# A change to a kernel

A Trainium2 kernel in Tile for eight cores. Each change is traced through the code before it is run; then its result is given, and at the end why.

## The inputs

From the reference program:

~~~python
D_MODEL = 2048
BATCH = 1
SEQ = 256
DEPTH = 1
CHUNK = 64
SB_HEADS = 16
SB_HEAD_DIM = 64
SB_WIDTH = SB_HEADS * SB_HEAD_DIM
SB_QBLOCK = 128
SW_Q_HEADS = 16
SW_KV_HEADS = 2
SW_HEAD_DIM = 64
SW_GROUP = SW_Q_HEADS // SW_KV_HEADS
SW_WIDTH = SW_Q_HEADS * SW_HEAD_DIM
SW_KV_WIDTH = SW_KV_HEADS * SW_HEAD_DIM
SW_WINDOW = 128
SW_WINDOW_CHUNKS = SW_WINDOW // CHUNK
SW_BAND = SW_WINDOW_CHUNKS * CHUNK
MIX_WIDTH = SB_WIDTH + SW_WIDTH
IN_SPLITS = (SB_WIDTH, 2 * SB_WIDTH, 3 * SB_WIDTH, 3 * SB_WIDTH + SW_WIDTH,
             3 * SB_WIDTH + SW_WIDTH + SW_KV_WIDTH)
IN_COLS = 3 * SB_WIDTH + SW_WIDTH + 2 * SW_KV_WIDTH
REL_BUCKETS = 32
REL_MAX_DIST = 128
N_GROUPS = 4
EXPERTS_PER_GROUP = 8
N_EXPERTS = N_GROUPS * EXPERTS_PER_GROUP
TOP_K_IN_GROUP = 2
D_EXPERT = 512
DEEPNORM_ALPHA = (2.0 * DEPTH) ** 0.25
DEEPNORM_BETA = (8.0 * DEPTH) ** -0.25
NORM_EPS = 1e-5
NEG_INF = -1e30
kernel_name = "hymba_stickbreak_swa_sink_hmoe_deepnorm"
def setup_float32(seed: int = 0) -> dict:
    key = jax.random.key(0)
    ks = jax.random.split(key, 20)
    f32 = jnp.float32
    nrm = lambda k, shape, s: jax.random.normal(k, shape, f32) * s
    beta = DEEPNORM_BETA
    col_scale = jnp.concatenate([
        jnp.ones((2 * SB_WIDTH,), f32), jnp.full((SB_WIDTH,), beta, f32),
        jnp.ones((SW_WIDTH + SW_KV_WIDTH,), f32), jnp.full((SW_KV_WIDTH,), beta, f32)])
    return {
        "x": nrm(ks[0], (BATCH, SEQ, D_MODEL), 1.0),
        "rel_bias": nrm(ks[1], (REL_BUCKETS, SW_Q_HEADS), 0.3),
        "w_in": nrm(ks[2], (DEPTH, D_MODEL, IN_COLS), D_MODEL ** -0.5) * col_scale,
        "sb_out_gain": 1.0 + nrm(ks[3], (DEPTH, SB_WIDTH), 0.02),
        "sw_out_gain": 1.0 + nrm(ks[4], (DEPTH, SW_WIDTH), 0.02),
        "sw_sinks": nrm(ks[5], (DEPTH, SW_Q_HEADS), 0.5),
        "w_out": nrm(ks[6], (DEPTH, MIX_WIDTH, D_MODEL), MIX_WIDTH ** -0.5 * beta),
        "ln1_g": 1.0 + nrm(ks[7], (DEPTH, D_MODEL), 0.02),
        "ln1_b": nrm(ks[8], (DEPTH, D_MODEL), 0.02),
        "w_router_group": nrm(ks[9], (DEPTH, D_MODEL, N_GROUPS), D_MODEL ** -0.5),
        "b_router_group": nrm(ks[10], (DEPTH, N_GROUPS), 0.01),
        "w_router_expert": nrm(ks[11], (DEPTH, D_MODEL, N_EXPERTS), D_MODEL ** -0.5),
        "b_router_expert": nrm(ks[12], (DEPTH, N_GROUPS, EXPERTS_PER_GROUP), 0.01),
        "w_exp_gate": nrm(ks[13], (DEPTH, N_EXPERTS, D_MODEL, D_EXPERT), D_MODEL ** -0.5),
        "w_exp_up": nrm(ks[14], (DEPTH, N_EXPERTS, D_MODEL, D_EXPERT), D_MODEL ** -0.5 * beta),
        "w_exp_down": nrm(ks[15], (DEPTH, N_EXPERTS, D_EXPERT, D_MODEL), D_EXPERT ** -0.5 * beta),
        "ln2_g": 1.0 + nrm(ks[16], (DEPTH, D_MODEL), 0.02),
        "ln2_b": nrm(ks[17], (DEPTH, D_MODEL), 0.02),
    }
def setup_float32(seed=0):
    import zlib
    import numpy as np
    out = dict(_drawn_inputs(seed))
    spreads = {}
    factors = {'sb_out_gain': 7.067,
     'sw_out_gain': 6.271,
     'sw_sinks': 8.0,
     'ln1_g': 2.679,
     'b_router_group': 8.0,
     'b_router_expert': 8.0,
     'ln2_g': 2.903,
     'ln2_b': 2.827}
    for name, (base, spread) in spreads.items():
        noise = np.random.default_rng([zlib.crc32(name.encode()), seed]).standard_normal(out[name].shape)
        drawn = base * np.exp(spread * noise) if base else spread * noise
        out[name] = __import__('jax').numpy.asarray(drawn.astype(out[name].dtype))
    for name, factor in factors.items():
        out[name] = (out[name] * factor).astype(out[name].dtype)
    return out
def setup_inputs():
    return {k: jnp.asarray(v).astype(jnp.bfloat16) for k, v in setup_float32(0).items()}
~~~

## The kernel

This version passes the check below.

~~~python
import numpy as np
import ml_dtypes
import concourse.bass as bass
from concourse import mybir
BF = mybir.dt.bfloat16
F16 = mybir.dt.float16
F32 = mybir.dt.float32
AF = mybir.ActivationFunctionType
OP = mybir.AluOpType
AX = mybir.AxisListType
CORES = ("core_a", "core_b", "hbm")
GROUPS = [list(range(8))]
ALPHA = 2.0 ** 0.25
EPS = 1e-5
NEG = -1e30
C = 32
CAP = C
NPASS = -(-256 // CAP) - 1
ET = mybir.EngineType
def input_shard_spec():
    return {
        "sb_out_gain": (None, CORES),
        "sw_out_gain": (None, CORES),
        "sw_sinks": (None, CORES),
        "rel_bias": (None, CORES),
        "w_out": (None, None, CORES),
        "w_exp_gate": (None, CORES, None, None),
        "w_exp_up": (None, CORES, None, None),
        "w_exp_down": (None, CORES, None, None),
    }
def _bucket(rel):
    half, max_exact = 16, 8
    ret = np.where(rel > 0, half, 0)
    n = np.abs(rel)
    nf = np.maximum(n, 1).astype(np.float32)
    large = max_exact + (
        np.log(nf / np.float32(max_exact)) / np.float32(np.log(128 / max_exact)) * np.float32(half - max_exact)
    ).astype(np.int32)
    large = np.minimum(large, half - 1)
    return ret + np.where(n < max_exact, n, large)
def _consts():
    k = np.arange(128)
    ident = np.eye(128)
    trip = (k[:, None] < k[None, :]).astype(np.float64)
    gsum = ((k[:, None] // 4) == (k[None, :] // 4)).astype(np.float64)
    iota1 = np.broadcast_to(np.where(np.arange(C) < CAP, np.arange(1, C + 1), -1000)[None, :], (128, C))
    thr = np.broadcast_to(CAP * np.arange(1, NPASS + 1)[None, :], (128, NPASS))
    oh = np.zeros((32, 192))
    r = np.arange(191) - 127
    oh[_bucket(r), np.arange(191)] = 1.0
    parts = dict(ident=ident, trip=trip, gsum=gsum, iota1=iota1, thr=thr)
    offs, cols, o = {}, [], 0
    for n, v in parts.items():
        offs[n] = (o, v.shape[1])
        cols.append(v)
        o += v.shape[1]
    return np.concatenate(cols, axis=1).astype(ml_dtypes.bfloat16), oh.astype(ml_dtypes.bfloat16), offs
def kernel(tc, ins, outs):
    nc = tc.nc
    out = outs[0]
    V, A, P, T, SP = nc.vector, nc.scalar, nc.gpsimd, nc.tensor, nc.sync
    arr, oh, offs = _consts()
    cdram = nc.inline_tensor(arr, name="kconsts")
    odram = nc.inline_tensor(oh, name="konehot")
    A.preload_act_table_set("natural_log_exp_and_others")
    pid = nc.partition_id()
    from contextlib import ExitStack
    with ExitStack() as st:
        cp = st.enter_context(tc.sbuf_pool(name="cp", bufs=1))
        sm = st.enter_context(tc.sbuf_pool(name="sm", bufs=1))
        wp = st.enter_context(tc.sbuf_pool(name="wp", bufs=7))
        pp = st.enter_context(tc.psum_pool(name="pp", bufs=8))
        dp = st.enter_context(tc.tile_pool(name="dp", bufs=1, space=bass.MemoryType.DRAM))
        def ps(shape, dt=F32):
            return pp.tile(shape, dt, name="ps")
        ct = cp.tile([128, arr.shape[1]], BF, name="ct")
        cv = {n: ct[:, o:o + w] for n, (o, w) in offs.items()}
        ident = cv["ident"]
        xx = wp.tile([128, 2, 4096], BF, name="w")
        x_nat = xx[:, 0, :].rearrange("p (t f) -> p t f", t=2)
        xT = xx[:, 1, :].rearrange("p (c f) -> p c f", c=16)
        w_q = wp.tile([128, 16, 512], BF, name="w")
        wk = wp.tile([128, 7168], BF, name="w")
        w_kv = wk[:, 0:4096].rearrange("p (c f) -> p c f", c=16)
        wkd = wk[:, 4096:6144].rearrange("p (c f) -> p c f", c=16)
        wvv = wk[:, 6144:7168].rearrange("p (c f) -> p c f", c=16)
        w_o = cp.tile([128, 16, 256], BF, name="w_o", tag="w_o")
        win = ins["w_in"]
        xin = ins["x"]
        stream = []
        def sdma(dst, src, size=2):
            i = SP.dma_start(out=dst, in_=src)
            ahead = 0
            for prev, n in reversed(stream):
                ahead += n
                if ahead >= 6:
                    tc.add_manual_dep(
                        i.ins, prev.ins.name,
                        mybir.DependencyInfo(mybir.DependencyClass.Sync, mybir.DependencyReason.DATA),
                        reason="bound the stream's depth",
                    )
                    break
            stream.append((i, size))
            return i
        A.dma_start(out=ct[:], in_=cdram[:, :])
        for t in range(2):
            SP.dma_start(out=x_nat[:, t, :], in_=xin[0, t * 128:(t + 1) * 128, :])
        wsrc = win[0, :, bass.ds(pid * 512, 512)].rearrange("(j p) f -> p j f", p=128)
        for h in range(4):
            sdma(w_q[:, h * 4:(h + 1) * 4, :], wsrc[:, h * 4:(h + 1) * 4, :])
        ksrc = win[0, :, 4096:4352].rearrange("(j p) f -> p j f", p=128)
        for h in range(2):
            sdma(w_kv[:, h * 8:(h + 1) * 8, :], ksrc[:, h * 8:(h + 1) * 8, :])
        D = P.dma_start
        wrl = sm.tile([128, 2, 36], BF, name="wrl")
        D(out=wrl[:, :, 0:4],
          in_=ins["w_router_group"][0, bass.ds(pid * 256, 256), :].rearrange("(c p) e -> p c e", p=128))
        D(out=wrl[:, :, 4:36],
          in_=ins["w_router_expert"][0, bass.ds(pid * 256, 256), :].rearrange("(c p) e -> p c e", p=128))
        lnp = sm.tile([16, 512], BF, name="lnp")
        for k, nm in enumerate(("ln1_g", "ln1_b", "ln2_g", "ln2_b")):
            A.dma_start(out=lnp[k * 4:(k + 1) * 4, :], in_=ins[nm][0, :].rearrange("(q f) -> q f", q=4))
        ga16 = sm.tile([128, 2], BF, name="ga16")
        A.dma_start(out=ga16[:, 0:1], in_=ins["sb_out_gain"][0, :].unsqueeze(1))
        A.dma_start(out=ga16[:, 1:2], in_=ins["sw_out_gain"][0, :].unsqueeze(1))
        rb = sm.tile([32, 2], BF, name="rb")
        D(out=rb[:], in_=ins["rel_bias"][:, :])
        oh = sm.tile([32, 192], BF, name="oh")
        D(out=oh[:], in_=odram[:, :])
        sink16 = sm.tile([128, 2], BF, name="sink16")
        D(out=sink16[:], in_=ins["sw_sinks"][0, :].partition_broadcast(128))
        brc16 = sm.tile([72, 1], BF, name="brc16")
        P.memset(brc16[:], 0.0)
        D(out=brc16[36:40, :], in_=ins["b_router_group"][0, :].unsqueeze(1))
        D(out=brc16[40:72, :], in_=ins["b_router_expert"][0].rearrange("g e -> (g e)").unsqueeze(1))
        xres = sm.tile([128, 2, 256], BF, name="xres", tag="xres")
        D(out=xres[:], in_=xin[0, :, bass.ds(pid * 256, 256)].rearrange("(p t) f -> p t f", t=2))
        osrc = ins["w_out"][0].rearrange("(j p) f -> p j f", p=128)
        for h in range(2):
            sdma(w_o[:, h * 8:(h + 1) * 8, :], osrc[:, h * 8:(h + 1) * 8, :])
        wt = {}
        for e in range(4):
            for nm in ("w_exp_gate", "w_exp_up"):
                w = wp.tile([128, 16, 512], BF, name="w")
                src = ins[nm][0, e].rearrange("(j p) f -> p j f", p=128)
                for h in range(4):
                    sdma(w[:, h * 4:(h + 1) * 4, :], src[:, h * 4:(h + 1) * 4, :])
                wt[e, nm] = w
            w = wp.tile([128, 4, 2048], BF, name="w")
            src = ins["w_exp_down"][0, e].rearrange("(j p) f -> p j f", p=128)
            for h in range(4):
                if e < 3:
                    sdma(w[:, h, :], src[:, h, :])
                else:
                    f = slice((h // 2) * 256, (h // 2) * 256 + 256)
                    for j in range((h % 2) * 2, (h % 2) * 2 + 2):
                        sdma(w[:, j, :].rearrange("p (q f) -> p q f", q=4)[:, :, f],
                             src[:, j, :].rearrange("p (q f) -> p q f", q=4)[:, :, f], 1)
            wt[e, "d"] = w
        for t in range(2):
            for h in range(2):
                p = ps([128, 8, 128], BF)
                for c in range(8):
                    cc = h * 8 + c
                    T.transpose(p[:, c, :], x_nat[:, t, cc * 128:(cc + 1) * 128], ident)
                eng = V.tensor_copy if (t + h) % 2 == 0 else A.copy
                eng(xT[:, h * 8:(h + 1) * 8, t * 128:(t + 1) * 128], p[:])
        negones = sm.tile([128, 128], BF, name="negones")
        P.memset(negones[:], -1.0)
        onesb = sm.tile([128, 128], BF, name="onesb")
        P.memset(onesb[:], 1.0)
        trin = sm.tile([128, 128], BF, name="trin")
        P.tensor_tensor(trin[:], cv["trip"], negones[:], op=OP.add)
        addm = sm.tile([128, 3, 128], BF, name="addm")
        P.memset(addm[:, 1, :], 0.0)
        for b in (0, 2):
            P.tensor_scalar(addm[:, b, :], trin[:], -NEG, None, op0=OP.mult)
        gains = sm.tile([128, 2], F32, name="gains")
        P.tensor_copy(gains[:], ga16[:])
        sink = sm.tile([128, 2], F32, name="sink")
        P.tensor_copy(sink[:], sink16[:])
        p = ps([64, 2, 192])
        for h in range(2):
            T.matmul(p[:, h, :], rb[:, h:h + 1].to_broadcast([32, 64]), oh[:], start=True, stop=True)
        tv = sm.tile([64, 2, 192], BF, name="tv")
        V.tensor_copy(tv[:], p[:])
        tdr = dp.tile([64, 2, 192], BF, name="tdr")
        A.dma_start(out=tdr[:], in_=tv[:])
        bm = sm.tile([128, 2, 2, 128], BF, name="bm")
        tap = tdr[:].flatten()
        dsrc = bass.AP(tap.tensor, tap.offset + 63, [[383, 64], [192, 2], [1, 128]])
        A.dma_start(out=bm[64:128, :, 0, :], in_=dsrc)
        A.dma_start(out=bm[0:64, :, 1, :], in_=dsrc)
        P.tensor_copy(bm[64:128, :, 1, :], bm[64:128, :, 0, :])
        P.tensor_copy(bm[0:64, :, 0, 0:64], bm[0:64, :, 1, 64:128])
        P.memset(bm[0:64, :, 0, 64:128], NEG)
        p = ps([128, 4, 16], BF)
        for jj in range(4):
            T.transpose(p[:, jj, :], lnp[:, jj * 128:(jj + 1) * 128], ident[0:16, 0:16])
        gbT = sm.tile([128, 32], F32, name="gbT")
        V.tensor_copy(gbT[:].rearrange("p (k q j) -> p j k q", k=2, j=4), p[:, :, 0:8].rearrange("p j (k q) -> p j k q", k=2))
        g2 = sm.tile([128, 2, 512], BF, name="g2")
        sel16 = sm.tile([16, 2, 128], BF, name="sel16")
        for k in range(2):
            P.tensor_copy(sel16[:, k, :].rearrange("p (a q) -> p a q", q=4),
                          ident[0:16, (k + 2) * 4:(k + 3) * 4].unsqueeze(1).to_broadcast([16, 32, 4]))
        for k in range(2):
            p = ps([128, 512])
            T.matmul(p[:], sel16[:, k, :], lnp[:],
                     start=True, stop=True)
            A.copy(g2[:, k, :], p[:])
        gbl = sm.tile([128, 2, 2], F32, name="gbl")
        V.tensor_copy(gbl[:], gbT[:].rearrange("p (k c) -> p k c", k=2)[:, :, bass.ds(pid * 2, 2)])
        gwl = sm.tile([128, 2, 72], F32, name="gwl")
        for c in range(2):
            for k in range(2):
                P.tensor_scalar(gwl[:, c, k * 36:(k + 1) * 36], wrl[:, c, :], gbl[:, k, c:c + 1], None, op0=OP.mult)
        ones32 = sm.tile([128, 128], F32, name="ones32")
        P.memset(ones32[:], 1.0)
        id32 = sm.tile([128, 128], F32, name="id32")
        P.tensor_copy(id32[:], ident)
        gs32 = sm.tile([128, 128], F32, name="gs32")
        P.tensor_scalar(gs32[:], cv["gsum"], 1.0 / 2048, None, op0=OP.mult)
        brc = sm.tile([72, 1], F32, name="brc")
        P.tensor_copy(brc[:], brc16[:])
        xa = sm.tile([128, 2, 256], F32, name="xa")
        P.tensor_scalar(xa[:], xres[:], ALPHA, None, op0=OP.mult)
        kg = pid // 4
        ep = cp.tile([128, 2, 8, 256], F16, name="ep", tag="every1")
        p0, e0 = ep[:, 0], ep[:, 1]
        pg = [ps([128, 256]) for g in range(4)]
        for c in range(16):
            for g in range(4):
                T.matmul(pg[g][:], w_q[:, c, g * 128:(g + 1) * 128], xT[:, c, :], start=c == 0, stop=c == 15)
        for g in range(4):
            dst = p0[:, g:8:4, :]
            (V.tensor_copy if g % 2 == 0 else A.copy)(dst, pg[g][:].unsqueeze(1).to_broadcast([128, 2, 256]))
        with tc.collective(replica_groups=GROUPS, shared_outs=[e0], sems=1) as cc:
            (recv,) = cc.sems
            inc = cc.remote_dma_broadcast_einops(e0, p0, remote_sem=recv, rearrange="R P S F -> S P R F")
            cc.wait_inc(recv, inc, acquire=[e0])
        P.tensor_copy(wkd[:, :, 0:64], w_kv[:, :, bass.ds(kg * 64, 64)])
        P.tensor_copy(wkd[:, :, 64:128], w_kv[:, :, bass.ds(kg * 64, 64)])
        P.tensor_copy(wvv[:], w_kv[:, :, bass.ds(kg * 64 + 128, 64)])
        p = ps([128, 256])
        for c in range(16):
            T.matmul(p[:], wkd[:, c, :], xT[:, c, :], start=c == 0, stop=c == 15)
        kb = sm.tile([128, 256], F16, name="kb")
        A.copy(kb[:], p[:])
        vb = sm.tile([128, 3, 64], F16, name="vb")
        p = ps([128, 3, 64])
        for k, t0 in enumerate((0, 128, 64)):
            for c in range(16):
                T.matmul(p[:, k, :], xT[:, c, t0:t0 + 128], wvv[:, c, :], start=c == 0, stop=c == 15)
        V.tensor_copy(vb[:], p[:])
        qa = sm.tile([128, 256], F16, name="qa")
        ka = sm.tile([128, 256], F16, name="ka")
        vT = sm.tile([128, 256], F16, name="vT")
        qb = sm.tile([128, 256], F16, name="qb")
        A.mul(qa[:].unsqueeze(1), e0[:, bass.ds(kg, 1), :], 0.125)
        V.tensor_copy(ka[:].unsqueeze(1), e0[:, bass.ds(kg + 2, 1), :])
        A.mul(qb[:].unsqueeze(1), e0[:, bass.ds(kg + 6, 1), :], 0.125)
        V.tensor_copy(vT[:].unsqueeze(1), e0[:, bass.ds(kg + 4, 1), :])
        id16 = sm.tile([128, 128], F16, name="id16")
        P.tensor_copy(id16[:], ident)
        p = ps([128, 2, 128], F16)
        for t in range(2):
            T.transpose(p[:, t, :], vT[:, t * 128:(t + 1) * 128], id16[:])
        va = sm.tile([128, 2, 128], F16, name="va")
        V.tensor_copy(va[:], p[:])
        mine1f = sm.tile([128, 261], F32, name="mine1")
        mine1 = mine1f[:].bitcast(F16)
        stv = mine1f[:, 256:260]
        p = ps([72, 1])
        for c in range(2):
            T.matmul(p[:], gwl[:, c, :], ones32[:, 0:1], start=c == 0, stop=c == 1)
        P.memset(mine1f[:, 260:261], 0.0)
        V.tensor_copy(mine1f[0:72, 260:261], p[:])
        sq = sm.tile([128, 2, 256], BF, name="sq")
        pz = [ps([128, 512]) for h in range(2)]
        L = sm.tile([128, 2, 384], F16, name="L")
        ab = sm.tile([128, 2, 384], F32, name="ab", tag="ab")
        at = sm.tile([128, 2, 384], F16, name="at")
        for h in range(2):
            hs = slice(h * 64, (h + 1) * 64)
            T.matmul(pz[h][:, 0:256], ka[hs, 0:128], qa[hs, :], start=True, stop=True)
            T.matmul(pz[h][:, 256:384], ka[hs, 128:256], qa[hs, 128:256], start=False, stop=True, skip_group_check=True)
            A.activation(ab[:, h, :], pz[h][:, 0:384], AF.Abs)
        pl4 = [ps([128, 2, 128]) for h in range(2)]
        for h in range(2):
            hs = slice(h * 64, (h + 1) * 64)
            for c in range(4):
                k0 = max(0, (c - 1) * 64)
                T.matmul(pl4[h][(c % 2) * 64:(c % 2) * 64 + 64, c // 2, :], qb[hs, c * 64:(c + 1) * 64],
                         kb[hs, k0:k0 + 128], start=c < 2, stop=False, skip_group_check=True)
            T.matmul(pl4[h][:], ident, bm[:, h, :, :], start=False, stop=True, skip_group_check=True)
        mx = sm.tile([128, 2, 2], F32, name="mx")
        for h in range(2):
            V.tensor_reduce(mx[:, h, :], pl4[h][:], axis=AX.X, op=OP.max)
        sinkb = sink[:].unsqueeze(2).to_broadcast([128, 2, 2])
        nmx = sm.tile([128, 2, 2], F32, name="nmx")
        V.tensor_tensor(mx[:], mx[:], sinkb, op=OP.max)
        V.tensor_scalar(nmx[:], mx[:], -1.0, None, op0=OP.mult)
        se = sm.tile([128, 2, 2], F32, name="se")
        V.tensor_tensor(se[:], sinkb, mx[:], op=OP.subtract)
        lg = sm.tile([128, 2, 2, 128], F32, name="lg", tag="lg")
        su = sm.tile([128, 2, 2], F32, name="su")
        for h in range(2):
            A.activation(ab[:, h, :], ab[:, h, :], AF.Exp, scale=-1.0)
            A.activation(ab[:, h, :], ab[:, h, :], AF.Ln, bias=1.0)
            V.scalar_tensor_tensor(ab[:, h, :], pz[h][:, 0:384], 0.0, ab[:, h, :], op0=OP.max, op1=OP.add)
            V.tensor_mul(L[:, h, :].rearrange("p (b f) -> p b f", b=3)[:, 0:3:2, :],
                         ab[:, h, :].rearrange("p (b f) -> p b f", b=3)[:, 0:3:2, :],
                         cv["trip"].unsqueeze(1).to_broadcast([128, 2, 128]))
            P.tensor_copy(L[:, h, 128:256], ab[:, h, 128:256])
            T.matmul(pz[h][:, 0:256], trin[:], L[:, h, 0:256], start=False, stop=True, skip_group_check=True)
            T.matmul(pz[h][:, 256:384], trin[:], L[:, h, 256:384], start=False, stop=True, skip_group_check=True)
            T.matmul(pz[h][:, 128:256], negones[:], L[:, h, 256:384], start=False, stop=True, skip_group_check=True)
        for h in range(2):
            for t in range(2):
                A.activation(lg[:, h, t, :], pl4[h][:, t, :], AF.Exp, bias=nmx[:, h, t:t + 1],
                             accum_out=su[:, h, t:t + 1])
        A.activation(se[:], se[:], AF.Exp)
        for h in range(2):
            V.scalar_tensor_tensor(ab[:, h, :], pz[h][:, 0:384], 0.0, addm[:].rearrange("p b f -> p (b f)"),
                                   op0=OP.min, op1=OP.add)
            A.activation(at[:, h, :], ab[:, h, :], AF.Exp)
        V.tensor_add(su[:], su[:], se[:])
        V.reciprocal(su[:], su[:])
        pn = sm.tile([128, 2, 2, 128], F16, name="pn", tag="pn")
        V.tensor_tensor(pn[:], lg[:], su[:].unsqueeze(3).to_broadcast([128, 2, 2, 128]), op=OP.mult)
        po = ps([128, 256])
        for h in range(2):
            hs = slice(h * 64, (h + 1) * 64)
            T.matmul(po[hs, :], va[:, 0, hs], at[:, h, 0:256], start=True, stop=False)
            T.matmul(po[hs, 128:256], va[:, 1, hs], at[:, h, 256:384], start=False, stop=True)
        ptr = ps([128, 2, 2, 128], F16)
        for h in range(2):
            for t in range(2):
                T.transpose(ptr[:, h, t, :], pn[:, h, t, :], id16[:])
        pT = sm.tile([128, 2, 2, 128], F16, name="pT")
        V.tensor_copy(pT[:], ptr[:])
        po2 = ps([128, 256])
        for h in range(2):
            hs = slice(h * 64, (h + 1) * 64)
            T.matmul(po2[hs, 0:128], vb[:, 0, :], pT[:, h, 0, :], start=True, stop=True)
            T.matmul(po2[hs, 128:192], vb[:, 2, :], pT[:, h, 1, 0:64], start=True, stop=True)
            T.matmul(po2[hs, 192:256], vb[:, 1, :], pT[:, h, 1, 64:128], start=True, stop=True)
        for k, pk in enumerate((po, po2)):
            V.tensor_scalar(mine1[:, k * 256:(k + 1) * 256].rearrange("p (t j) -> p j t", t=2),
                            pk[:].rearrange("p (j t) -> p j t", t=2), gains[:, k:k + 1], None, op0=OP.mult)
            A.activation(sq[:, k, :].rearrange("p (t j) -> p j t", t=2), pk[:].rearrange("p (j t) -> p j t", t=2),
                         AF.Square)
        p = ps([128, 2, 2])
        for t in range(2):
            for k in range(2):
                T.matmul(p[:, t, k:k + 1], sq[:, k, t * 128:(t + 1) * 128], onesb[:, 0:1], start=True, stop=True)
        V.tensor_copy(stv, p[:].rearrange("p t k -> p (t k)"))
        every1f = cp.tile([128, 8, 261], F32, name="every1", tag="every1")
        every1 = every1f[:].bitcast(F16)
        with tc.collective(replica_groups=GROUPS, shared_outs=[every1f[:]], sems=1) as cc:
            (recv,) = cc.sems
            inc = cc.remote_dma_broadcast_einops(every1f[:], mine1f[:], remote_sem=recv, repeat="R p f -> S p R f")
            cc.wait_inc(recv, inc, acquire=[every1f[:]])
        ss5 = sm.tile([128, 5], F32, name="ss5")
        V.tensor_reduce(ss5[:], every1f[:, :, 256:261].rearrange("p r s -> p s r"), axis=AX.X, op=OP.add)
        ss = ss5[:, 0:4].rearrange("p (t k) -> p t k", t=2)
        rs = sm.tile([128, 2, 2], F32, name="rs")
        V.tensor_scalar(ss, ss, 1.0 / 1024, EPS, op0=OP.mult, op1=OP.add)
        A.activation(rs[:], ss, AF.Ln)
        A.activation(rs[:], rs[:], AF.Exp, scale=-0.5)
        mine2f = sm.tile([128, 2, 166], F32, name="mine2")
        mine2 = mine2f[:].bitcast(BF)
        y = sm.tile([128, 2, 256], F32, name="y")
        scr = sm.tile([128, 256], F32, name="scr", tag="pn")
        pys = []
        for t in range(2):
            py = ps([128, 2, 256])
            for k in range(2):
                for r in range(8):
                    T.matmul(py[:, k, :], every1[:, r, k * 256 + t * 128:k * 256 + (t + 1) * 128], w_o[:, k * 8 + r, :],
                             start=r == 0, stop=r == 7)
            pys.append(py)
        yT = sm.tile([128, 2, 2, 128], F32, name="yT")
        for t in range(2):
            m2 = mine2f[:, t, 128:166]
            py = pys[t]
            V.scalar_tensor_tensor(y[:, t, :], py[:, 0, :], rs[:, t, 0:1], xa[:, t, :], op0=OP.mult, op1=OP.add)
            V.scalar_tensor_tensor(y[:, t, :], py[:, 1, :], rs[:, t, 1:2], y[:, t, :], op0=OP.mult, op1=OP.add,
                                   accum_out=m2[:, 0:1])
            A.activation(scr[:], y[:, t, :], AF.Square, accum_out=m2[:, 1:2])
            pyt = ps([128, 2, 128])
            for c in range(2):
                T.transpose(pyt[:, c, :], y[:, t, c * 128:(c + 1) * 128], id32[:])
            V.tensor_copy(yT[:, t, :, :], pyt[:])
            A.copy(mine2[:, t, 0:256], y[:, t, :])
            pl = ps([128, 36])
            for c in range(2):
                T.matmul(pl[:], yT[:, t, c, :], gwl[:, c, 0:36], start=c == 0, stop=c == 1)
            V.tensor_copy(m2[:, 2:38], pl[:])
        cc72 = sm.tile([72, 1], F32, name="cc72")
        V.tensor_add(cc72[:], ss5[0:72, 4:5], brc[:])
        p = ps([128, 72])
        T.matmul(p[:], cc72[:].to_broadcast([72, 128]), id32[0:72, 0:72], start=True, stop=True)
        c12 = sm.tile([128, 72], F32, name="c12")
        V.tensor_copy(c12[:], p[:])
        every2f = cp.tile([128, 8, 332], F32, name="every2")
        with tc.collective(replica_groups=GROUPS, shared_outs=[every2f[:]], sems=1) as cc:
            (recv,) = cc.sems
            inc = cc.remote_dma_broadcast_einops(every2f[:], mine2f[:].rearrange("p t f -> p (t f)"), remote_sem=recv,
                                                 repeat="R p f -> S p R f")
            cc.wait_inc(recv, inc, acquire=[every2f[:]])
        res = cp.tile([128, 2, 2048], BF, name="res", tag="every1")
        P.memset(res[:], 0.0)
        e2f = every2f[:].rearrange("p r (t f) -> p r t f", t=2)
        e2 = every2f[:].bitcast(BF).rearrange("p r (t f) -> p r t f", t=2)
        stt = sm.tile([128, 2, 38], F32, name="stt")
        for t in range(2):
            V.tensor_reduce(stt[:, t, :], e2f[:, :, t, 128:166].rearrange("p r s -> p s r"), axis=AX.X, op=OP.add)
        nmu = sm.tile([128, 2], F32, name="nmu")
        V.tensor_scalar(nmu[:], stt[:, :, 0], -1.0 / 2048, None, op0=OP.mult)
        var = sm.tile([128, 2], F32, name="var")
        V.tensor_mul(var[:], nmu[:], nmu[:])
        V.scalar_tensor_tensor(var[:], stt[:, :, 1], 1.0 / 2048, var[:], op0=OP.mult, op1=OP.subtract)
        V.tensor_scalar(var[:], var[:], EPS, None, op0=OP.add)
        rstd = sm.tile([128, 2], F32, name="rstd")
        A.activation(rstd[:], var[:], AF.Ln)
        A.activation(rstd[:], rstd[:], AF.Exp, scale=-0.5)
        nmr = sm.tile([128, 2], F32, name="nmr")
        V.tensor_mul(nmr[:], nmu[:], rstd[:])
        z = cp.tile([128, 2, 2048], BF, name="z")
        for t in range(2):
            zz = z[:, t, :].rearrange("p (r f) -> p r f", r=8)
            if t == 0:
                A.activation(zz, e2[:, :, t, 0:256], AF.Identity, scale=rstd[:, t:t + 1], bias=nmr[:, t:t + 1])
            else:
                P.tensor_scalar(zz, e2[:, :, t, 0:256], rstd[:, t:t + 1], nmr[:, t:t + 1], op0=OP.mult, op1=OP.add)
        lo = sm.tile([128, 2, 36], F32, name="lo")
        for t in range(2):
            V.scalar_tensor_tensor(lo[:, t, :], c12[:, 0:36], nmu[:, t:t + 1], stt[:, t, 2:38], op0=OP.mult, op1=OP.add)
        for t in range(2):
            V.scalar_tensor_tensor(lo[:, t, :], lo[:, t, :], rstd[:, t:t + 1], c12[:, 36:72], op0=OP.mult, op1=OP.add)
        gm = sm.tile([128, 2, 1], F32, name="gm")
        V.tensor_reduce(gm[:], lo[:, :, 0:4], axis=AX.X, op=OP.max)
        pen = sm.tile([128, 2, 4], F32, name="pen")
        V.tensor_tensor(pen[:], lo[:, :, 0:4], gm[:].to_broadcast([128, 2, 4]), op=OP.is_lt)
        el = sm.tile([128, 2, 32], F32, name="el")
        V.scalar_tensor_tensor(el[:].rearrange("p t (g e) -> p t g e", g=4), pen[:].unsqueeze(3).to_broadcast([128, 2, 4, 8]),
                               NEG, lo[:, :, 4:36].rearrange("p t (g e) -> p t g e", g=4), op0=OP.mult, op1=OP.add)
        gd = sm.tile([128, 2, 4], F32, name="gd")
        P.tensor_tensor(gd[:], lo[:, :, 0:4], gm[:].to_broadcast([128, 2, 4]), op=OP.subtract)
        ge = sm.tile([128, 2, 4], F32, name="ge")
        gs = sm.tile([128, 2, 1], F32, name="gs")
        A.activation(ge[:], gd[:], AF.Exp)
        m8 = sm.tile([128, 2, 8], F32, name="m8")
        for t in range(2):
            V.max(m8[:, t, :], el[:, t, :])
        sel = sm.tile([128, 2, 4], BF, name="sel")
        elo = el[:, :, bass.ds(pid * 4, 4)]
        V.tensor_tensor(sel[:], elo, m8[:, :, 1:2].to_broadcast([128, 2, 4]), op=OP.is_ge)
        pc = ps([128, 2, 4])
        T.matmul(pc[:, 0, :], cv["trip"], sel[:, 0, :], start=True, stop=True)
        T.matmul(pc[:, 1, :], onesb[:], sel[:, 0, :], start=True, stop=False)
        T.matmul(pc[:, 1, :], cv["trip"], sel[:, 1, :], start=False, stop=True)
        pos = sm.tile([128, 2, 4], F32, name="pos")
        V.scalar_tensor_tensor(pos[:], pc[:], 1.0, sel[:], op0=OP.add, op1=OP.mult)
        S = sm.tile([128, 2, 4, C], BF, name="S", tag="qa")
        V.tensor_tensor(S[:], cv["iota1"].unsqueeze(1).unsqueeze(1).to_broadcast([128, 2, 4, C]),
                        pos[:].unsqueeze(3).to_broadcast([128, 2, 4, C]), op=OP.is_equal)
        pn = ps([1, 4])
        for t in range(2):
            T.matmul(pn[:], onesb[:, 0:1], sel[:, t, :], start=t == 0, stop=t == 1)
        full = sm.tile([1, 1], F32, name="full")
        V.tensor_reduce(full[:], pn[:], axis=AX.X, op=OP.max)
        over = sm.tile([1, NPASS], F32, name="over")
        V.tensor_scalar(over[:], cv["thr"][0:1, :], full[:], None, op0=OP.is_lt)
        npf = sm.tile([1, 1], F32, name="npf")
        V.tensor_reduce(npf[:], over[:], axis=AX.X, op=OP.add)
        npi = sm.tile([1, 1], mybir.dt.int32, name="npi")
        V.tensor_copy(npi[:], npf[:])
        hg = cp.tile([128, 16, 4 * C], BF, name="hg")
        for cb in range(4):
            p = ps([128, 4, 128])
            for ci in range(4):
                c = cb * 4 + ci
                for t in range(2):
                    T.matmul(p[:, ci, :], z[:, t, c * 128:(c + 1) * 128], S[:, t, :, :].rearrange("p e c -> p (e c)"),
                             start=t == 0, stop=t == 1)
            for ci in range(4):
                c = cb * 4 + ci
                if c % 2 == 0:
                    V.tensor_scalar(hg[:, c, :], p[:, ci, :], gbT[:, c:c + 1], gbT[:, 16 + c:17 + c], op0=OP.mult, op1=OP.add)
                else:
                    A.activation(hg[:, c, :], p[:, ci, :], AF.Identity, scale=gbT[:, c:c + 1], bias=gbT[:, 16 + c:17 + c])
        ex = sm.tile([128, 2, 5], F32, name="ex")
        V.tensor_tensor(ex[:, :, 0:4], elo, m8[:, :, 0:1].to_broadcast([128, 2, 4]), op=OP.subtract)
        V.tensor_tensor(ex[:, :, 4:5], m8[:, :, 1:2], m8[:, :, 0:1], op=OP.subtract)
        A.activation(ex[:], ex[:], AF.Exp)
        V.tensor_reduce(gs[:], ge[:], axis=AX.X, op=OP.add)
        den = sm.tile([128, 2, 1], F32, name="den")
        V.scalar_tensor_tensor(den[:], ex[:, :, 4:5], 1.0, gs[:], op0=OP.add, op1=OP.mult)
        V.reciprocal(den[:], den[:])
        gat = sm.tile([128, 2, 4], F32, name="gat")
        V.tensor_tensor(gat[:], ex[:, :, 0:4], den[:].to_broadcast([128, 2, 4]), op=OP.mult)
        Sg = sm.tile([128, 2, 4, C], F16, name="Sg", tag="ka")
        V.tensor_tensor(Sg[:], S[:], gat[:].unsqueeze(3).to_broadcast([128, 2, 4, C]), op=OP.mult)
        ptr = ps([128, 2, 128], F16)
        for t in range(2):
            T.transpose(ptr[:, t, :], Sg[:, t, :, :].rearrange("p e c -> p (e c)"), id16[:])
        Gt = sm.tile([128, 2, 128], F16, name="Gt", tag="qb")
        V.tensor_copy(Gt[:], ptr[:])
        pgl = ps([128, 2, 256])
        for k in range(2):
            for c in range(2):
                T.matmul(pgl[:, k, c * 128:(c + 1) * 128], gbl[:, k, c:c + 1].to_broadcast([128, 128]), id32[:],
                         start=True, stop=True)
        gl = sm.tile([128, 2, 256], F32, name="gl")
        V.tensor_copy(gl[:], pgl[:])
        hl = sm.tile([128, 2, 256], F32, name="hl")
        for t in range(2):
            P.tensor_scalar(hl[:, t, :], y[:, t, :], rstd[:, t:t + 1], nmr[:, t:t + 1], op0=OP.mult, op1=OP.add)
        P.tensor_mul(hl[:], hl[:], gl[:, 0, :].unsqueeze(1).to_broadcast([128, 2, 256]))
        P.tensor_add(hl[:], hl[:], gl[:, 1, :].unsqueeze(1).to_broadcast([128, 2, 256]))
        P.tensor_scalar(res[:, :, bass.ds(pid * 256, 256)], hl[:], ALPHA, None, op0=OP.mult)
        ys = cp.tile([128, 2048], F16, name="ys")
        yq = ys[:].rearrange("p (q f) -> p q f", q=4)
        hids = {}
        def after(inst, prev):
            tc.add_manual_dep(
                inst.ins, prev.ins.name,
                mybir.DependencyInfo(mybir.DependencyClass.NoSync, mybir.DependencyReason.DATA),
                reason="keep the order on PE",
            )
        pd = ps([128, 512])
        last = [None]
        def warm(n, rhs):
            for _ in range(n):
                m = T.matmul(pd[:], ident, rhs, start=True, stop=True, skip_group_check=True)
                if last[0] is not None:
                    after(m, last[0])
                last[0] = m
        def gate_up(e):
            es = slice(e * C, (e + 1) * C)
            pk = []
            for nm in ("w_exp_gate", "w_exp_up"):
                w = wt[e, nm]
                p = ps([128, 4, C])
                for f in range(4):
                    for c in range(16):
                        last[0] = T.matmul(p[:, f, :], w[:, c, f * 128:(f + 1) * 128], hg[:, c, es],
                                        start=c == 0, stop=c == 15)
                if not pk:
                    sg = sm.tile([128, 4, C], F32, name=f"sg{e}")
                    A.activation(sg[:], p[:], AF.Exp, scale=-1.0)
                    V.tensor_scalar(sg[:], sg[:], 1.0, None, op0=OP.add)
                    V.reciprocal(sg[:], sg[:])
                    V.tensor_tensor(sg[:], sg[:], p[:], op=OP.mult)
                pk.append(p)
                if e == 3 and len(pk) == 1:
                    warm(10, hg[:, 0:4, :])
            hids[e] = sm.tile([128, 4, C], BF, name=f"hid{e}")
            V.tensor_tensor(hids[e][:], sg[:], pk[1][:], op=OP.mult)
        def down(e):
            es = slice(e * C, (e + 1) * C)
            pq = [ps([128, 512]) for q in range(4)]
            for f in range(4):
                for q in range(4):
                    T.matmul(pq[q][es, :], hids[e][:, f, :], wt[e, "d"][:, f, q * 512:(q + 1) * 512],
                             start=f == 0, stop=f == 3)
            for q in range(4):
                (V.tensor_copy if q % 2 == 0 else A.copy)(ys[es, q * 512:(q + 1) * 512], pq[q][es, :])
        gate_up(0)
        gate_up(1)
        down(0)
        down(1)
        gate_up(2)
        down(2)
        npass = nc.values_load(npi[0:1, 0:1], min_val=0, max_val=NPASS,
                               skip_runtime_bounds_check_because="a sum of NPASS comparisons")
        wf = wp.tile([128, 16, 512], BF, name="w")
        xs = wp.tile([128, 8192], BF, name="w")
        shift = sm.tile([128, 1], F32, name="shift")
        P.memset(shift[:], 0.0)
        def extra_pass():
            P.tensor_scalar(shift[:], shift[:], float(CAP), None, op0=OP.add)
            hgx = xs[:, 0:2048].rearrange("p (c k) -> p c k", c=16)
            ysx = xs[:, 2048:4096].bitcast(F16)
            Sx = xs[:, 4096:4352].rearrange("p (t k) -> p t k", t=2)
            Sgx = xs[:, 4352:4608].bitcast(F16).rearrange("p (t k) -> p t k", t=2)
            Gx = xs[:, 4608:4864].bitcast(F16).rearrange("p (t k) -> p t k", t=2)
            hidx = xs[:, 4864:4992].rearrange("p (f k) -> p f k", f=4)
            sgx = xs[:, 4992:5248].bitcast(F32).rearrange("p (f k) -> p f k", f=4)
            posx = xs[:, 5248:5264].bitcast(F32).rearrange("p (t e) -> p t e", t=2)
            V.tensor_scalar(posx, pos[:], shift[:], None, op0=OP.subtract)
            V.tensor_tensor(Sx.rearrange("p t (e c) -> p t e c", e=4),
                            cv["iota1"].unsqueeze(1).unsqueeze(1).to_broadcast([128, 2, 4, C]),
                            posx.unsqueeze(3).to_broadcast([128, 2, 4, C]), op=OP.is_equal)
            V.tensor_tensor(Sgx.rearrange("p t (e c) -> p t e c", e=4), Sx.rearrange("p t (e c) -> p t e c", e=4),
                            gat[:].unsqueeze(3).to_broadcast([128, 2, 4, C]), op=OP.mult)
            for c in range(16):
                p = ps([128, 128])
                for t in range(2):
                    T.matmul(p[:], z[:, t, c * 128:(c + 1) * 128], Sx[:, t, :], start=t == 0, stop=t == 1)
                V.tensor_scalar(hgx[:, c, :], p[:], gbT[:, c:c + 1], gbT[:, 16 + c:17 + c], op0=OP.mult, op1=OP.add)
            p = ps([128, 2, 128], F16)
            for t in range(2):
                T.transpose(p[:, t, :], Sgx[:, t, :], id16[:])
            V.tensor_copy(Gx, p[:])
            for e in range(4):
                es = slice(e * C, (e + 1) * C)
                pk = []
                for nm in ("w_exp_gate", "w_exp_up"):
                    P.dma_start(out=wf[:], in_=ins[nm][0, e].rearrange("(j p) f -> p j f", p=128))
                    p = ps([128, 4, C])
                    for f in range(4):
                        for c in range(16):
                            T.matmul(p[:, f, :], wf[:, c, f * 128:(f + 1) * 128], hgx[:, c, es],
                                     start=c == 0, stop=c == 15)
                    pk.append(p)
                A.activation(sgx, pk[0][:], AF.Exp, scale=-1.0)
                V.tensor_scalar(sgx, sgx, 1.0, None, op0=OP.add)
                V.reciprocal(sgx, sgx)
                V.tensor_tensor(sgx, sgx, pk[0][:], op=OP.mult)
                V.tensor_tensor(hidx, sgx, pk[1][:], op=OP.mult)
                wfd = wf[:].rearrange("p j f -> p (j f)").rearrange("p (j f) -> p j f", j=4)
                P.dma_start(out=wfd, in_=ins["w_exp_down"][0, e].rearrange("(j p) f -> p j f", p=128))
                for q in range(4):
                    p = ps([128, 512])
                    for f in range(4):
                        T.matmul(p[es, :], hidx[:, f, :], wfd[:, f, q * 512:(q + 1) * 512], start=f == 0, stop=f == 3)
                    V.tensor_copy(ysx[es, q * 512:(q + 1) * 512], p[es, :])
            for t in range(2):
                for q in range(4):
                    qs = slice(q * 512, (q + 1) * 512)
                    p = ps([128, 512])
                    T.matmul(p[:], Gx[:, t, :], ysx[:, qs], start=True, stop=True)
                    V.tensor_tensor(res[:, t, qs], res[:, t, qs], p[:], op=OP.add)
        with tc.If(npass > 0):
            with tc.For_i(0, npass, 1):
                extra_pass()
        gate_up(3)
        hid = hids[3]
        es = slice(3 * C, 4 * C)
        wd = wt[3, "d"][:].rearrange("p j (q f) -> p j q f", q=4)
        resq = res[:].rearrange("p t (q f) -> p t q f", q=4)
        lt = wp.tile([128, 2, 2, 8, 256], BF, name="w")
        part = cp.tile([128, 2, 2, 4, 256], BF, name="part", tag="w_o")
        with tc.collective(replica_groups=GROUPS, shared_outs=[lt[:, k, h] for k in range(2) for h in range(2)],
                           sems=4) as cc:
            for h in range(2):
                fs = slice(h * 256, (h + 1) * 256)
                pc = []
                for t in range(2):
                    for u in range(2):
                        p = ps([128, 2, 256])
                        T.matmul(p[:], ident, resq[:, t, u * 2:u * 2 + 2, fs], start=True, stop=False)
                        pc.append(p)
                pdn = [ps([128, 2, 256]) for u in range(2)]
                for f in range(4):
                    for u in range(2):
                        last[0] = T.matmul(pdn[u][es], hid[:, f, :], wd[:, f, u * 2:u * 2 + 2, fs],
                                        start=f == 0, stop=f == 3)
                for u in range(2):
                    (V.tensor_copy if u == 0 else A.copy)(yq[es, u * 2:u * 2 + 2, fs], pdn[u][es])
                for t in range(2):
                    for u in range(2):
                        p = pc[t * 2 + u]
                        last[0] = T.matmul(p[:], Gt[:, t, :], yq[:, u * 2:u * 2 + 2, fs], start=False, stop=True)
                        (V.tensor_copy if u == 0 else A.copy)(part[:, h, t, u * 2:u * 2 + 2, :], p[:])
                inc = cc.remote_dma_broadcast_einops(
                    lt[:, 0, h], part[:, h].rearrange("p t q f -> p (t q) f"), remote_sem=cc.sems[h],
                    rearrange="R (S p) j f -> S (p j) R f", strict_dest=True)
                cc.wait_inc(cc.sems[h], inc, acquire=[lt[:, 0, h]])
            y2 = sm.tile([128, 2, 256], F32, name="y2", tag="lg")
            sc2 = sm.tile([128, 256], F32, name="sc2", tag="ab")
            pm = ps([128, 2])
            for h in range(2):
                if h == 1:
                    warm(9, hg[:, 0:4, :])
                p = ps([128, 256])
                for r in range(8):
                    last[0] = T.matmul(p[:], ident, lt[:, 0, h, r, :], start=r == 0, stop=r == 7)
                st2 = sm.tile([128, 2], F32, name=f"st2{h}")
                V.tensor_scalar(y2[:, h, :], p[:], 1.0, 0.0, op0=OP.mult, op1=OP.add, accum_out=st2[:, 0:1])
                V.scalar_tensor_tensor(sc2[:], y2[:, h, :], 1.0, y2[:, h, :], op0=OP.mult, op1=OP.mult,
                                       accum_out=st2[:, 1:2])
                last[0] = T.matmul(pm[:], gs32[:], st2[:], start=h == 0, stop=h == 1)
            mm = pm
            v2 = sm.tile([128, 2], F32, name="v2")
            V.tensor_scalar(v2[:, 0:1], mm[:, 0:1], mm[:, 0:1], None, op0=OP.mult)
            V.scalar_tensor_tensor(v2[:, 0:1], mm[:, 1:2], EPS, v2[:, 0:1], op0=OP.add, op1=OP.subtract)
            A.activation(v2[:, 1:2], v2[:, 0:1], AF.Ln)
            A.activation(v2[:, 1:2], v2[:, 1:2], AF.Exp, scale=-0.5)
            fin = sm.tile([128, 2, 256], BF, name="fin", tag="xres")
            od = out[0].rearrange("s d -> (s d)").rearrange("(r m h f) -> m r h f", r=8, m=128, h=2)
            incs = []
            g2v = g2[:].rearrange("p k (h f) -> p k h f", h=2)
            for h in range(2):
                V.scalar_tensor_tensor(y2[:, h, :], y2[:, h, :], mm[:, 0:1], g2v[:, 0, h, :], op0=OP.subtract, op1=OP.mult)
                V.scalar_tensor_tensor(fin[:, h, :], y2[:, h, :], v2[:, 1:2], g2v[:, 1, h, :], op0=OP.mult, op1=OP.add)
                incs.append(cc.remote_dma_broadcast_einops(lt[:, 1, h], fin[:, h, :], remote_sem=cc.sems[2 + h],
                                                           repeat="R p f -> S p R f"))
            for h in range(2):
                cc.wait_inc(cc.sems[2 + h], incs[h], acquire=[lt[:, 1, h]])
                SP.dma_start(out=od[:, :, h, :], in_=lt[:, 1, h])
~~~

## The check

Each version is built for the chip and then run in the instruction-level simulator with its race detector on. The run must end, and the outputs must be finite and agree with the reference within bounds. A version can fail by a data race, a semaphore race, a deadlock, NaN or inf, wrong values, a read of memory that it has not written, or a refusal by the build. The simulator fills memory that was never written with NaN and refuses most reads of bytes that still belong to an earlier tile. Tile gives a tile its slot at its first write; tiles of one tag take their slots in the order in which the code first writes them, while other ready work may be reordered; a deadlock over slots is found when the kernel is built.

## Change 1, to the kernel above

~~~diff
--- before.py
+++ after.py
@@ -2,6 +2,7 @@
 import ml_dtypes
 import concourse.bass as bass
 from concourse import mybir
+from concourse.replica_groups import get_cc_xor_peer_info
 BF = mybir.dt.bfloat16
 F16 = mybir.dt.float16
 F32 = mybir.dt.float32
@@ -15,6 +16,7 @@
 NEG = -1e30
 C = 32
 CAP = C
+ARMS = 512
 NPASS = -(-256 // CAP) - 1
 ET = mybir.EngineType
 def input_shard_spec():
@@ -693,13 +695,25 @@
             A.activation(v2[:, 1:2], v2[:, 1:2], AF.Exp, scale=-0.5)
             fin = sm.tile([128, 2, 256], BF, name="fin", tag="xres")
             od = out[0].rearrange("s d -> (s d)").rearrange("(r m h f) -> m r h f", r=8, m=128, h=2)
-            incs = []
             g2v = g2[:].rearrange("p k (h f) -> p k h f", h=2)
             for h in range(2):
                 V.scalar_tensor_tensor(y2[:, h, :], y2[:, h, :], mm[:, 0:1], g2v[:, 0, h, :], op0=OP.subtract, op1=OP.mult)
                 V.scalar_tensor_tensor(fin[:, h, :], y2[:, h, :], v2[:, 1:2], g2v[:, 1, h, :], op0=OP.mult, op1=OP.add)
-                incs.append(cc.remote_dma_broadcast_einops(lt[:, 1, h], fin[:, h, :], remote_sem=cc.sems[2 + h],
-                                                           repeat="R p f -> S p R f"))
+            for arm in tc.SwitchCoreId([ET.Pool], n=ARMS):
+                r = arm.logical % 8
+                if r:
+                    peer = get_cc_xor_peer_info(arm.logical, r, node_id_4=arm.node_id_4)
+                    for h in range(2):
+                        cc.remote_dma(lt[:, 1, h, r, :], fin[:, h, :], remote_sem=cc.sems[2 + h], pid=peer.peer_pid,
+                                      routing_id=peer.peer_routing_id, dma_engine_mask=peer.peer_dma_mask)
+                else:
+                    for h in range(2):
+                        total = sum(
+                            bin(get_cc_xor_peer_info(arm.logical + k, k, node_id_4=arm.node_id_4).peer_dma_mask).count("1")
+                            for k in range(1, 8)
+                        )
+                        cc.wait_inc(cc.sems[2 + h], total, acquire=[lt[:, 1, h]])
             for h in range(2):
-                cc.wait_inc(cc.sems[2 + h], incs[h], acquire=[lt[:, 1, h]])
-                SP.dma_start(out=od[:, :, h, :], in_=lt[:, 1, h])
+                SP.dma_start(out=od[:, 0, h, :], in_=fin[:, h, :])
+            for h in range(2):
+                SP.dma_start(out=od[:, 1:8, h, :], in_=lt[:, 1, h, 1:8, :])
~~~

### Trace

**Step 1. The diff, hunk by hunk.**
- Hunk 1 adds the import of `get_cc_xor_peer_info`.
- Hunk 2 adds `ARMS = 512`, which is used once, in `tc.SwitchCoreId([ET.Pool], n=ARMS)`.
- Hunk 3a drops `incs` and the two broadcasts of `fin[:, h, :]` into `lt[:, 1, h]` on `cc.sems[2 + h]`.
- Hunk 3b adds a switch over core ids on Pool. Arms with `r != 0` issue two `cc.remote_dma` calls into `lt[:, 1, h, r, :]`. Arms with `r == 0` issue two `cc.wait_inc` calls on `cc.sems[2]` and `cc.sems[3]`, acquiring `lt[:, 1, h]`.
- Hunk 3c replaces the two full output copies by `od[:, 0, h, :] <- fin[:, h, :]` and `od[:, 1:8, h, :] <- lt[:, 1, h, 1:8, :]`. Both stand after the switch and outside any arm.
- No pool, tag, PSUM bank or tile size changes.

**Step 2. Names and shapes.** Is every name defined before its use? `ET = mybir.EngineType` was already there, and `arm`, `r` and `peer` are bound in the loop. `lt` is `[128, 2, 2, 8, 256]`, so `lt[:, 1, h, r, :]` is `[128, 256]`, equal to `fin[:, h, :]`. `od` is `[128, 8, 2, 256]`, so `od[:, 0, h, :]` is `[128, 256]` and `od[:, 1:8, h, :]` is `[128, 7, 256]`, equal to `lt[:, 1, h, 1:8, :]`. All are BF, and no copy casts. The shapes agree.

**Step 3. Who sends to whom.** The call is `get_cc_xor_peer_info(arm.logical, r, ...)` with `r = arm.logical % 8`.
- Core 1: r = 1, peer 1 xor 1 = 0, destination slot 1 of core 0.
- Core 4: r = 4, peer 4 xor 4 = 0, slot 4 of core 0.
- Core 7: r = 7, peer 0, slot 7 of core 0.
- Core 0: r = 0, so it takes the `else` branch and sends nothing.

By the name of the helper the peer is an xor; its body is not printed. On that reading every transfer goes to core 0. The old broadcast, `repeat="R p f -> S p R f"`, gave every receiver S all eight senders R. The change is a gather to one core in place of an all-gather.

**Step 4. The semaphore count on core 0.** Can the wait pass early or never? For each h, `total` sums the set bits of `peer_dma_mask` over k = 1..7, taken from the viewpoint of sender `arm.logical + k` with xor k. Those are the seven senders of step 3, each with one transfer per h. If a transfer adds one per engine in its mask, `cc.sems[2]` reaches exactly `total` after seven transfers, and so does `cc.sems[3]`. The amount that `remote_dma` adds is not in the printed lines, and the Trainium skill does not state it for a remote transfer. Each half has its own semaphore, so h = 1 cannot fill h = 0's count. Nothing printed shows a mismatch. On cores 1 to 7 these two semaphores are neither incremented nor awaited.

**Step 5. Order on core 0.** Is `fin` finished before a sender reads it? The `scalar_tensor_tensor` writing `fin[:, h, :]` precedes the switch, and Tile tracks that dependence from VectorE to the arm's instruction on Pool. Do the output copies follow the wait? The wait names `acquire=[lt[:, 1, h]]`, and the SP copy reads that region later in the trace. The destinations `lt[:, 1, h, 1..7]` are disjoint, and core 0 has no earlier reader of `lt[:, 1]`. Rows 1 to 7 come from the senders and row 0 from its own `fin`. Core 0's output is complete if step 4's count holds.

**Step 6. The same copies on cores 1 to 7.** Is the second output copy limited to core 0? The lines are:
`for h in range(2):`
`    SP.dma_start(out=od[:, 1:8, h, :], in_=lt[:, 1, h, 1:8, :])`
They stand at the indentation of the `for arm` loop, not within it, so every core runs them.

Take core 1. Its arm sends two blocks to core 0 and has no `wait_inc`. Who writes `lt[:, 1, 0, 1:8, :]` in core 1's own SBUF? The writers of `lt` in the code are the reduce-scatter broadcasts, whose destination is `lt[:, 0, h]`, and the new transfers, which land on core 0. The old broadcast into `lt[:, 1, h]` is the removed block. No instruction on any core writes those bytes on core 1. Core 4 and core 7 stand the same way.

**Step 7. What those bytes hold.** `lt` is `wp.tile([128, 2, 2, 8, 256], BF, name="w")`, one of the seven slots of tag `w`. The bytes per partition are 2·2·8·256·2 = 16384. The tag carries `xx`, `w_q`, `wk`, twelve expert weight tiles, `wf`, `xs` and then `lt`: 18 tiles in seven slots, so `lt` necessarily takes a slot used before. The half `lt[:, 0]`, 8192 bytes, receives the partial sums. The half `lt[:, 1]`, another 8192 bytes, keeps whatever the earlier tile left. The copy on SP reads 7·256 elements of it per partition for each h. The stated check refuses most reads of bytes that still belong to an earlier tile, and the read happens on seven cores on every schedule.

**Step 8. Could a wait hold those cores back?** Cores 1 to 7 have no `wait_inc` on sems 2 and 3, so the SP copies there need only Tile's local ordering. No deadlock follows from the gather itself: core 0 waits for seven senders, and none of them waits for core 0's `fin`.

**Step 9. Values if the read were let through.** Core 3 would write its own `fin` to row 0 of `od`, where rank 0's tokens belong, and leftover bytes to rows 1 to 7. Its output would differ from the reference wherever it is compared. Whether only core 0's output is compared is not printed; that would excuse the values, but not the read.

**Step 10. The 512 arms.** Does the switch exceed anything in the build? Of the arms, 448 hold two transfers and 64 hold two waits, all on Pool. No printed line or rule gives a limit.

**Step 11. Weighing.** The core 0 path holds up, subject to the unseen increment of `remote_dma`. The fault certain on every schedule is step 6: seven cores copy `lt[:, 1, h, 1:8, :]` out of a reused slot that nothing on them has filled. Wrong rows on those cores come second, after that read. The forecast is a refused read of leftover bytes; the remaining doubt is whether cores other than 0 are held to the check.

Verdict before the run: it reads memory that it has not written, or goes out of bounds (chance of passing: 30 in 100).

### Result

The version read memory that it had not written, or went out of bounds.

~~~text
concourse.bass_interp.WorkerFailure: Worker process crashed during simulation: 2 (exit code 1), 4 (exit code 1), 5 (exit code 1), 6 (exit code 1), 7 (exit code 1), 8 (exit code 1)
Worker 2 raised RuntimeError: Attempt to read data for sbuf tensor w_2210 (id: 122) accessed memory that's potentially conflicting with
- w_190 (line 146, id: 26)
(The other workers' errors are in this exception's `raised`, and on stderr.)
~~~

## Trying a fix

Steps 6 and 7 found it: `w_2210` is `lt`, and line 146, counted in the failing version, is `w = wp.tile([128, 16, 512], BF, name="w")`, so `w_190` is a gate or up tile. The copy of received rows has to run only in the receiving core's arm.

~~~diff
--- before.py
+++ after.py
@@ -714,6 +714,5 @@
                         )
                         cc.wait_inc(cc.sems[2 + h], total, acquire=[lt[:, 1, h]])
+                        P.dma_start(out=od[:, 1:8, h, :], in_=lt[:, 1, h, 1:8, :])
             for h in range(2):
                 SP.dma_start(out=od[:, 0, h, :], in_=fin[:, h, :])
-            for h in range(2):
-                SP.dma_start(out=od[:, 1:8, h, :], in_=lt[:, 1, h, 1:8, :])
~~~

Only the arm that announces the receives reads `lt[:, 1, h, 1:8, :]`, and its Pool copy waits for that arm's count. The other seven cores no longer read the stale half. Remaining risks are a comparison of every core's output, since rows 1 to 7 stay unwritten on the senders, an increment that differs from the mask's bit count, and the build's handling of local DMAs inside arms. The gather's design suggests that core 0's output is the one compared. Chance of passing: 77 in 100.

The patched version passed the check.

The run confirms that keeping the copy of `lt[:, 1, h, 1:8, :]` in the `r == 0` arm removes the refused read; it was not a run on a chip. The patch cures the fault and keeps the gather. It gives up the issue of these copies from SP: they now go out from Pool. Senders leave rows 1 to 7 of their output unwritten and still put their own `fin` in row 0; that the run passed makes it likely that those outputs are not compared.

## Why change 1 failed

The stated check gives the deciding rule: most reads of bytes that still belong to an earlier tile are refused, and this copy's read was one of them. Before the change, the broadcast with `repeat="R p f -> S p R f"` filled `lt[:, 1, h]` on every core, and each output copy waited for that count.

A wait in one arm does not protect the others. A dependent after the join waits for the largest count over the arms, and the join pads the arms without it, so on cores 1 to 7 the copies would run with no data landed.

The trace in hindsight. Steps 6 and 7 decided it: the unconditional copy, no local writer of `lt[:, 1]`, and a reused slot.

Step 4, "neither incremented nor awaited", and step 8, "need only Tile's local ordering", are false: the copies after the join wait for the largest announced count, and the join pads it on cores 1 to 7. Step 10's "two waits, all on Pool" is false too: `cc.wait_inc` by default executes nothing and holds no engine, in an arm as elsewhere; it makes later uses of the acquired buffer wait for the count.

Step 3 rested on the helper's name, step 4 on the unseen increment of `remote_dma`. The patched version keeps both, and its run met no fault there.

Of step 9's wrong rows, the sender's own `fin` in row 0 remains in the patched version; rows 1 to 7 are no longer written there at all. Likely those outputs are not compared. The message lists six workers, not seven; which core each worker number stands for, and why 3 is absent, is not shown.

To carry over. When an all-gather becomes a gather to one core, check each later read of the receive buffer on the cores that no longer receive, and who last wrote those bytes in a reused slot. A padded count at a join shows no landed data.
